# A change to a kernel

A Trainium2 kernel in raw Bass. Each change is traced through the code before it is run; then its result is given, and at the end why.

## The inputs

From the reference program:

~~~python
D_MODEL = 1024
BATCH = 1
SEQ = 1024
DEPTH = 2
N_MIXERS = 2
GRID_W = 64
N_MEM = 256
MEM_HEADS = 4
MEM_DH = 64
MEM_W = MEM_HEADS * MEM_DH
NA_HEADS = 12
NA_DH = 64
NA_W = NA_HEADS * NA_DH
WIN_H_MAX = 8
WIN_W = 16
ML_HEADS = 4
ML_DH = 192
ML_W = ML_HEADS * ML_DH
CONV_K = 5
CHUNK = 128
MIX_W = NA_W + MEM_W
N_EXPERTS = 16
N_GROUPS = 4
EXPERTS_PER_GROUP = N_EXPERTS // N_GROUPS
TOP_K = 2
D_EXPERT = 512
MOE_BLOCK = 128
ALPHA = (2 * DEPTH) ** 0.25
BETA = (8 * DEPTH) ** -0.25
LN_EPS = 1e-5
CHUNK_2 = 64
Q_BLOCK = 128
EPS = 1e-6
ROPE_THETA = 10000.0
RET_HEADS = 4
RET_HEAD_DIM = 64
RET_WIDTH = RET_HEADS * RET_HEAD_DIM
MLA_HEADS = 8
MLA_NOPE = 64
MLA_ROPE = 32
MLA_V = 64
MLA_WIDTH = MLA_HEADS * MLA_V
MLA_Q_RANK = 256
MLA_KV_RANK = 128
GLA_HEADS = 4
GLA_DK = 32
GLA_DV = 64
GLA_KWIDTH = GLA_HEADS * GLA_DK
GLA_WIDTH = GLA_HEADS * GLA_DV
GLA_GATE_RANK = 16
GLA_TAU = 16.0
MIX_WIDTH = RET_WIDTH + MLA_WIDTH + GLA_WIDTH
_drawn_inputs = setup_inputs
def setup_inputs(seed=0):
    out = dict(first_inputs(seed))
    for name, value in second_inputs(seed + 1).items():
        if name != "x":
            out[name + "_2"] = value
    return out
def setup_inputs(seed=0):
    import zlib
    import numpy as np
    out = dict(_drawn_inputs(seed))
    spreads = {}
    factors = {'mem_ln_g': 3.775,
     'mem_ln_b': 3.294,
     'na_rpb': 4.027,
     'ml_skip': 4.178,
     'norm_w_2': 6.975,
     'ada_b_2': 2.887,
     'mla_q_norm_2': 8.0,
     'w_uq_2': 2.735,
     'mla_kv_norm_2': 8.0,
     'gla_b_g2_2': 8.0,
     'gla_norm_2': 8.0,
     'final_norm_2': 2.885}
    for name, (base, spread) in spreads.items():
        noise = np.random.default_rng([zlib.crc32(name.encode()), seed]).standard_normal(out[name].shape)
        drawn = base * np.exp(spread * noise) if base else spread * noise
        out[name] = jnp.asarray(drawn.astype(out[name].dtype))
    for name, factor in factors.items():
        out[name] = (out[name] * factor).astype(out[name].dtype)
    return out
~~~

## The kernel

This version passes the check below. Parts that the changes do not touch are left out, as marked.

~~~python
from contextlib import contextmanager
import numpy as np
import concourse.bass as bass
from concourse import mybir
F32 = mybir.dt.float32
F32R = mybir.dt.float32r
I32 = mybir.dt.int32
U32 = mybir.dt.uint32
ALU = mybir.AluOpType
ACT = mybir.ActivationFunctionType
AX = mybir.AxisListType
P = 128
D = 1024
SEQ = 1024
TILES = SEQ // P
KT = D // P
BANK = 512
BANKS = 8
# ... lines 19 to 21 left out
DEPTH = 2
# ... lines 23 to 25 left out
HEAD = 64
# ... lines 27 to 29 left out
PAIRS = NA_HEADS // 2
GRID_W = 64
# ... lines 32 to 34 left out
RPB_H = 2 * WIN_H - 1
RPB_W = 2 * WIN_W - 1
KB = 1024
BASE = 16512
AT_X = 0
AT_XT = 32 * KB
AT_WORK = 64 * KB
# ... lines 42 to 44 left out
        self.io, self.mem = io, mem
# ... lines 46 to 55 left out
def stage(nc, *names):
    sems = [nc.alloc_semaphore(f"{n}_{nc.next_id()}") for n in names]
    with nc.Block() as block:
        yield block, dict(zip(names, sems))
    nc.clear_and_free_semaphores(sems)
    nc.all_engine_barrier()
# ... lines 62 to 64 left out
    def at(self, name, offset, shape, dtype=F32):
        self.n += 1
        size = int(np.prod(shape[1:])) * 4
        assert offset + size <= 207 * KB, (name, offset, size)
        return self.nc.alloc_sbuf_tensor_at(f"{name}_{self.n}", list(shape), dtype, offset=BASE + offset)
# ... lines 70 to 97 left out
    half = 32
# ... lines 99 to 113 left out
def copy_out(eng, dst, src, scale=None):
    if eng.engine == mybir.EngineType.Activation:
        return eng.activation(dst, src, ACT.Copy, scale=1.0 if scale is None else scale)
# ... lines 117 to 130 left out
def project(nc, core, chunks, slots, x, lows=None, highs=None, beside=None):
# ... lines 132 to 137 left out
        loaded = [s["weights_loaded0"], s["weights_loaded1"]]
# ... lines 139 to 143 left out
        def _(sp):
            if beside:
                beside.load(sp, s)
            for c, (view, _) in enumerate(chunks):
                if c >= 2:
                    sp.wait_ge(s["products_ready"], int(ends[c - 2]))
                sp.dma_start(slot(c), view).then_inc(loaded[c % 2], 16)
# ... lines 151 to 213 left out
        def _(act):
            if split_x:
                for high, whole in zip(x.high, x.whole):
                    act.activation(high, whole, ACT.Copy).then_inc(s["x_high"], 1)
            empty(act, 1)
    if highs is not None:
        x.split = True
def transpose_rows(nc, core, src, dst, tiles=TILES, cols=KT):
# ... lines 222 to 244 left out
        def _(dve):
            empty(dve, 0)
        @block.scalar
        def _(act):
            empty(act, 1)
def load_constants(nc, core):
    table = core.mem.at("consts", AT_CONST, [P, CONST_COLS])
    core.const_end = AT_CONST + (CONST_COLS * 4 + 63) // 64 * 64
    at = 0
    core.c = {}
    for name, v in CONSTS.items():
        core.c[name] = table[:, at:at + v.shape[1]]
# ... lines 257 to 259 left out
        def _(sp):
            sp.dma_start(table[:, :], core.io["consts"]).then_inc(s["loaded"], 16)
            sp.wait_ge(s["loaded"], 16)
def broadcast_rows(row):
    return row.rearrange("(a n) -> a n", a=1).to_broadcast([P, row.shape[0]])
# ... lines 265 to 269 left out
def memory_rows(nc, core, x):
    m = core.mem
    T = N_MEM // P
    rows = m.at("mem_rows", AT_WORK, [P, T, D])
    rowsT = m.at("mem_rowsT", AT_WORK + 8 * KB, [P, KT, N_MEM])
    gain = m.at("mem_gain", AT_WORK + 16 * KB, [P, D])
    bias = m.at("mem_bias", AT_WORK + 20 * KB, [P, D])
    stats = m.at("mem_stats", AT_WORK + 24 * KB, [P, T, 2, 6])
    mv = m.at("mem_mv", AT_WORK + 25 * KB, [P, T, 2])
    rstd = m.at("mem_rstd", AT_WORK + 26 * KB, [P, T])
    with stage(nc, "rows_loaded", "x_loaded", "steps", "variances", "deviations") as (block, s):
        @block.sync
        def _(sp):
            sp.dma_start(rows[:, :, :], core.io["mem"][0].rearrange("(t p) d -> p t d", p=P)).then_inc(s["rows_loaded"], 16)
            sp.dma_start(gain[:, :], broadcast_rows(core.io["mem_ln_g"])).then_inc(s["rows_loaded"], 16)
            sp.dma_start(bias[:, :], broadcast_rows(core.io["mem_ln_b"])).then_inc(s["rows_loaded"], 16)
            sp.dma_start(x[:, :, :], core.io["x"][0].rearrange("(t p) d -> p t d", p=P)).then_inc(s["x_loaded"], 16)
            sp.wait_ge(s["x_loaded"], 16)
        @block.scalar
        def _(act):
            act.wait_ge(s["variances"], 1)
            act.activation(rstd[:, :], mv[:, :, 1], ACT.Sqrt, bias=core.c["eps_ln"]).then_inc(s["deviations"], 1)
# ... lines 292 to 305 left out
    transpose_rows(nc, core, rows, rowsT, tiles=T)
# ... lines 307 to 319 left out
        for half in range(SEQ // BANK):
# ... lines 321 to 332 left out
    turned = core.mem.at("rpb_turned", AT_WORK, [P, PAIRS, RPB_H, GRID_W])
# ... lines 334 to 337 left out
        def _(dve):
            dve.memset(zero[0:90, :], 0.0).then_inc(s["zeroed"], 1)
            flat = "p a r c -> p (a r) c"
            for g in range(GROUPS):
                dve.wait_ge(s[f"loaded{g}"], 16 * 2 * PAIRS // GROUPS)
                dve.tensor_scalar(bias[:, pairs[g], :, :].rearrange(flat), turned[:, pairs[g], :, ::-1].rearrange(flat), -1.0, None,
                                  ALU.mult).then_inc(s["negated"], 1)
# ... lines 345 to 376 left out
def neighbourhood(nc, core, qT, kT, v, v_odd, bias, mixT):
# ... lines 378 to 394 left out
    with stage(nc, "zeroed", "rows_zeroed", "v_shifted", "outs_zeroed", "scores_ready", "biased", "probs_ready", "turned", "turned_copied", "values_ready",
               "inverted", "normed", "folded", "row_copied") as (block, s):
        @block.sync
        def _(sp):
            sp.dma_start(v_odd[0:64, 0:7, :], v[64:128, 0:7, :]).then_inc(s["v_shifted"], 16)
            sp.dma_start(v_odd[64:128, 0:7, :], v[0:64, 1:8, :]).then_inc(s["v_shifted"], 16)
            sp.wait_ge(s["zeroed"], 1)
            for b in range(pieces.shape[1]):
                sp.dma_start(pieces[:, b], zero[:, :].unsqueeze(1).to_broadcast([P, D // 256, 256])).then_inc(s["rows_zeroed"], 16)
            sp.wait_ge(s["rows_zeroed"], 16 * pieces.shape[1])
# ... lines 405 to 484 left out
        def _(act):
            for i in range(U + 4):
                if i < U:
                    act.wait_ge(s["biased"], i + 1)
                    act.activation(probs[:, i % NP, :], probs[:, i % NP, :], ACT.Exp, bias=low[:, i:i + 1], scale=-1.0,
                                   accum_out=sums[:, i:i + 1]).then_inc(s["probs_ready"], 1)
# ... lines 491 to 608 left out
def na_layer(nc, core, x):
    m = core.mem
    xT = m.at("na_xT", AT_XT, [P, KT, SEQ])
# ... lines 612 to 620 left out
    scale = -(HEAD ** -0.5)
# ... lines 622 to 636 left out
    bias = m.at("na_bias", AT_X, [P, PAIRS, RPB_H, GRID_W])
    bias_table(nc, core, bias)
    mixT = m.at("mixT", AT_XT, [P, KT, SEQ])
# ... lines 640 to 645 left out
def make_core(nc, io):
    core = Core(io, Memory(nc))
    core.psum = nc.alloc_psum_tensor("psum", [P, BANKS, BANK], F32)
    core.bank = [core.psum[:, i, :] for i in range(BANKS)]
    core.rpb_pad = nc.dram_tensor("rpb_pad", (NA_HEADS, RPB_H, 2 * GRID_W), F32, kind="Internal").ap()
    core.slot_ids = nc.dram_tensor("slot_ids", (35 * P, 1), U32, kind="Internal").ap()
    core.token_rows = nc.dram_tensor("token_rows", (SEQ, D), F32, kind="Internal").ap()
    core.expert_rows = nc.dram_tensor("expert_rows", (33 * P, D), F32, kind="Internal").ap()
    core.gate_rows = nc.dram_tensor("gate_rows", (96, 8, SEQ), F32, kind="Internal").ap()
    load_constants(nc, core)
    core.mem_kT = core.mem.at("mem_kT", core.const_end, [P, 2, N_MEM])
    core.mem_v = core.mem.at("mem_v", core.const_end + 2 * KB, [P, N_MEM // P, MEM_W])
    core.const_end += 4 * KB
    core.cos = core.mem.at("cos", core.const_end + 2 * KB, [P, TILES, 32])
    core.sin = core.mem.at("sin", core.const_end + 3 * KB, [P, TILES, 32])
    return core
N_GROUPS = 4
PER_GROUP = 4
TOP_K = 2
D_EXPERT = 512
MAX_BLOCKS = SEQ * TOP_K // P + N_EXPERTS
HT = D_EXPERT // P
class Modulation:
    WIDTH = 256
    CHUNKS = 3 * D // WIDTH
    COLUMN_CHUNKS = 2 * D // WIDTH
# ... lines 672 to 677 left out
        self.core, self.l = core, l
# ... lines 679 to 682 left out
        self.shift, self.scale = self.cols[:, 0:KT], self.cols[:, KT:2 * KT]
        self.gate = m.at("gate", core.const_end + (4 if l == 0 else -4) * KB, [P, D])
# ... lines 685 to 690 left out
        io, l = self.core.io, self.l
# ... lines 692 to 696 left out
    def load(self, eng, s, c):
        if c >= self.SLOTS:
            eng.wait_ge(s["ada_ready"], c - self.SLOTS + 1)
        view = rows_of(self.core.io["ada_w_2"][self.l])[:, :, c * self.WIDTH:(c + 1) * self.WIDTH]
# ... lines 701 to 732 left out
    def finish(self, dve, s):
        step = Steps(dve, s["mod_steps"])
        dve.wait_ge(s["ada_summed"], self.CHUNKS)
        step.mark(dve.tensor_tensor(self.gate[:, :], self.gate_banks.rearrange("p b n -> p (b n)"), self.gate[:, :], ALU.add))
        step.settle(dve.tensor_tensor(self.cols[:, :], self.col_bank, self.b_col[:, :], ALU.add))
        step.mark(dve.scalar_tensor_tensor(out=self.scale, in0=self.scale, scalar=1.0, in1=self.w_col[:, :], op0=ALU.add, op1=ALU.mult))
def residual_norm(nc, core, x, xT, gain, bias, parts, weights, source, spill, beside):
# ... lines 740 to 743 left out
    rstd = m.at("ln_rstd", top + 640, [P, TILES])
    shift = m.at("ln_shift", top + 704, [P, TILES])
    g_rows = m.at("ln_gain", AT_WORK + 104 * KB, [P, D])
# ... lines 747 to 752 left out
    with stage(nc, "vectors_loaded", "weights_loaded", "x_loaded", "products_ready", "summed", "measured", "variance_ready",
# ... lines 754 to 774 left out
        def _(pe):
# ... lines 776 to 788 left out
            for n in range(TILES * 2):
                t, k0 = n // 2, (n % 2) * 4
# ... lines 791 to 800 left out
        def _(dve):
            summed = Steps(dve, s["summed"])
            measured = Steps(dve, s["measured"])
            inverted = Steps(dve, s["inverted"])
# ... lines 805 to 836 left out
        def _(act):
            beside.activate(act, s)
            for t in range(TILES):
# ... lines 840 to 842 left out
                act.activation(x[:, t, :], x[:, t, :], ACT.Identity, bias=shift[:, t:t + 1], scale=rstd[:, t:t + 1]).then_inc(s["normed"], 1)
            for n in range(1, TILES * 2, 2):
                act.wait_ge(s["turned"], n + 1)
                act.activation(xT[:, 4:8, (n // 2) * P:(n // 2 + 1) * P],
                               core.bank[n % banks][:, :].rearrange("p (k q) -> p k q", k=4), ACT.Copy).then_inc(s["odd_emptied"], 1)
        @block.gpsimd
        def _(pool):
            for t in range(TILES):
                pool.wait_ge(s["gained"], t + 1)
                pool.tensor_tensor(x[:, t, :], x[:, t, :], b_rows[:, :], ALU.add).then_inc(s["rows_done"], 1)
def gathered_norm(nc, core, x, xT, gain, bias, experts, source, spill):
    m = core.mem
    top = core.const_end
    stats = m.at("ln_stats", top, [P, TILES, 2, 6])
    mv = m.at("ln_mv", top + 512, [P, TILES, 2])
    rstd = m.at("ln_rstd", top + 640, [P, TILES])
    shift = m.at("ln_shift", top + 704, [P, TILES])
    g_rows = m.at("ln_gain", AT_WORK + 104 * KB, [P, D])
# ... lines 861 to 870 stand in the diff
        def _(sp):
            for t in range(TILES):
                sp.dma_start(x[:, t, :], source[t * P:(t + 1) * P, :]).then_inc(loaded[t], 16)
                if t == 0:
                    sp.dma_start(g_rows[:, :], broadcast_rows(gain)).then_inc(s["vectors_loaded"], 16)
                    sp.dma_start(b_rows[:, :], broadcast_rows(bias)).then_inc(s["vectors_loaded"], 16)
            for t in range(TILES):
                sp.wait_ge(s["rows_done"], t + 1)
                sp.dma_start(spill[t * P:(t + 1) * P, :], x[:, t, :]).then_inc(s["rows_stored"], 16)
            sp.wait_ge(s["rows_stored"], 16 * TILES)
        @block.tensor
        def _(pe):
            for n in range(TILES * 2 if xT is not None else 0):
                t, k0 = n // 2, (n % 2) * 4
                if n % 2 == 0:
                    pe.wait_ge(s["rows_done"], t + 1)
                if n >= BANKS:
                    pe.wait_ge([s["even_emptied"], s["odd_emptied"]][n % 2], (n - BANKS) // 2 + 1)
# ... lines 889 to 893 left out
        def _(dve):
            summed = Steps(dve, s["summed"])
            measured = Steps(dve, s["measured"])
            inverted = Steps(dve, s["inverted"])
            shifted = Steps(dve, s["shift_ready"])
            dve.wait_ge(s["vectors_loaded"], 32)
            for i in range(TILES + TURN_LAG):
# ... lines 901 to 910 left out
                if 1 <= i <= TILES:
                    t = i - 1
                    dve.wait_ge(s["deviation_ready"], t + 1)
                    inverted.settle(dve.reciprocal(rstd[:, t:t + 1], rstd[:, t:t + 1]))
                    shifted.mark(dve.scalar_tensor_tensor(out=shift[:, t:t + 1], in0=mv[:, t, 0:1], scalar=-1.0,
                                                          in1=rstd[:, t:t + 1], op0=ALU.mult, op1=ALU.mult))
                    dve.wait_ge(s["normed"], t + 1)
                    dve.tensor_tensor(x[:, t, :], x[:, t, :], g_rows[:, :], ALU.mult).then_inc(s["gained"], 1)
                if i >= TURN_LAG and xT is not None:
                    t = i - TURN_LAG
# ... lines 921 to 931 stand in the diff
                    scale(i + 1)
                if i < TILES:
                    act.wait_ge(s["variance_ready"], i + 1)
                    act.activation(rstd[:, i:i + 1], mv[:, i, 1:2], ACT.Sqrt, bias=core.c["eps_ln"]).then_inc(s["deviation_ready"], 1)
                    act.wait_ge(s["shift_ready"], i + 1)
                    act.activation(x[:, i, :], x[:, i, :], ACT.Identity, bias=shift[:, i:i + 1], scale=rstd[:, i:i + 1]).then_inc(s["normed"], 1)
                if i >= TURN_LAG - 1 and xT is not None:
                    t = i - TURN_LAG + 1
# ... lines 940 to 945 stand in the diff
                for k in range(TOP_K):
                    pool.indirect_dma_start(out=bufs[:, t, k, :], out_offset=None, in_=core.expert_rows[:, :],
                                            in_offset=bass.IndirectOffsetOnAxis(ap=slots[:, k, t:t + 1], axis=0)
                                            ).then_inc(gathered[t], 16)
            for t in range(TILES):
                pool.wait_ge(s["gained"], t + 1)
                pool.tensor_tensor(x[:, t, :], x[:, t, :], b_rows[:, :], ALU.add).then_inc(s["rows_done"], 1)
# ... lines 953 to 970 left out
    loaded = [[nc.alloc_semaphore(f"{part}_loaded{i}_{layer}") for part in ("gate", "up", "down")] for i in range(2)]
# ... lines 972 to 1041 left out
        def _(act):
            act.wait_ge(s["logits_ready"], 1)
            act.activation(scores[:, :], b[0][:, 0:TE], ACT.Sigmoid).then_inc(s["scores_ready"], 1)
# ... lines 1045 to 1122 left out
    W = parts[0]
# ... lines 1124 to 1146 left out
    rows = m.at("e_rows", o, [P, D])
# ... lines 1148 to 1165 left out
        def _(sp):
            for e in range(1, N_EXPERTS):
                if e >= 2:
                    sp.wait_ge(s["out_ready"], end_of(sp, e - 2) * 2 + 2)
                load_expert(sp, parts, e, loaded)
# ... lines 1171 to 1333 left out
HF = ML_DH // 2
ML_TILES = ML_W // HF
# ... lines 1336 to 1338 left out
IEXP, CEXP, WEXP, FLOOR = range(4)
# ... lines 1340 to 1345 left out
    W = AT_WORK
# ... lines 1347 to 1366 left out
        project(nc, core, chunks, slots, x_parts, lows, highs, beside=Conv(core, xmT, xcT, 4 * c))
# ... lines 1368 to 1372 left out
    view = core.io["ml_w_qkv"][0].rearrange("a h (k p) e -> p (a h k) e", p=HF)
# ... lines 1374 to 1377 left out
    project(nc, core, [(view, [value_job(h, t) for h in range(ML_HEADS) for t in range(TILES)])], [wq], tiles_of(xmT))
# ... lines 1379 to 1384 left out
        for a, dst, scale in ((0, qT, None), (1, kT, k_scale)):
# ... lines 1386 to 1402 left out
    w_out = core.io["w_out"][1]
# ... lines 1404 to 1411 left out
        def _(pe):
            for n, (pairs, shape, _) in enumerate(jobs):
                if n >= BANKS:
                    pe.wait_ge(emptied[n % 2], (n - BANKS) // 2 + 1)
                ops = pairs(None)
                for k, (lhsT, rhs) in enumerate(ops):
                    mm = pe.matmul(core.bank[n % BANKS][0:shape[0], 0:shape[1]], lhsT, rhs, start=(k == 0), stop=(k == len(ops) - 1))
                mm.then_inc(s["products_ready"], 1)
# ... lines 1420 to 1425 left out
        def _(dve):
            empty(dve, 0)
        @block.scalar
        def _(act):
            empty(act, 1)
# ... lines 1431 to 1433 left out
        def _(dve):
            dve.memset(vals[:, :, :, ML_DH:ML_DH + 1], 1.0).then_inc(s["set"], 1)
            dve.wait_ge(s["set"], 1)
# ... lines 1437 to 1439 left out
        def _(act):
            for z in z_tiles:
                act.activation(z[:, :, :], z[:, :, :], ACT.Silu).then_inc(s["silu_done"], 1)
        @block.sync
        def _(sp):
            for n, z in enumerate(z_tiles):
                sp.wait_ge(s["silu_done"], n + 1)
                sp.dma_start(core.gate_rows[:, 4 * c + n, :], z[:, :, :].rearrange("p a b -> p (a b)")).then_inc(s["stored"], 16)
            sp.wait_ge(s["stored"], 16 * len(z_tiles))
# ... lines 1449 to 1451 left out
        self.core, self.xmT, self.xcT, self.first = core, xmT, xcT, first
        self.taps = core.mem.at("conv_w", core.const_end, [HF, ML_TILES, CONV_K])
        self.bias = core.mem.at("conv_b", core.const_end + 256, [HF, ML_TILES])
        self.added = 0
    def load(self, sp, s):
        io = self.core.io
        with sp.bass.allow_non_contiguous_dma(reason="a few weights a partition"):
# ... lines 1459 to 1489 left out
def ml_gates(nc, core, gates):
    m = core.mem
    o = AT_X + 24 * KB + 512
    def tile(name, cols, rows=P):
# ... lines 1494 to 1497 left out
    S = STREAMS
# ... lines 1499 to 1510 left out
    diag = tile("diag", S, S)
# ... lines 1512 to 1514 left out
    E = tile("exps", 4 * S)
    nu = tile("neg_u", S)
    nuT = tile("neg_uT", P, S)
    bank = core.bank
    c = core.c
    def col(direction, chunk):
        at = stream(direction, chunk, 0)
# ... lines 1522 to 1525 left out
        def _(sp):
            sp.dma_start(gb[:, :], broadcast_rows(core.io["ml_gate_b"][0].rearrange("g h -> (g h)"))).then_inc(s["loaded"], 16)
# ... lines 1528 to 1542 left out
        def _(act):
            act.wait_ge(s["abs_ready"], 1)
            act.activation(ab[:, :], ab[:, :], ACT.Exp, scale=-1.0).then_inc(s["exps"], 1)
            act.wait_ge(s["exps"], 1)
            act.activation(ab[:, :], ab[:, :], ACT.Ln, bias=c["ones"][:, 0:1]).then_inc(s["log_ready"], 1)
            act.wait_ge(s["exponents_ready"], 1)
            act.activation(E[:, :], E[:, :], ACT.Exp).then_inc(s["exps_ready"], 1)
# ... lines 1550 to 1576 left out
            dve.tensor_scalar(diag[:, :], c["ident"][0:S, 0:S], peak[:, 0:1], None, ALU.mult).then_inc(s["diag_ready"], 1)
# ... lines 1578 to 1601 left out
def recurrence(nc, core, h, qT, kT, keys, vals, table, hs):
    m = core.mem
    W = AT_WORK
# ... lines 1605 to 1613 left out
    bank, c, E = core.bank, core.c, table.E
    S = STREAMS
# ... lines 1616 to 1619 left out
    with stage(nc, "state_zeroed", "spread_ready", "raw_ready", "raw_copied", "masked", "decayed", "probs_ready", "kw_ready", "intra_ready",
# ... lines 1621 to 1662 left out
        def _(act):
# ... lines 1664 to 1673 left out
            for i in range(U + 1):
# ... lines 1675 to 1679 left out
                if i >= 1:
# ... lines 1681 to 1685 left out
                    act.activation(carried[:, u % 2, :], bank[2 + u % 2][:, 0:DV], ACT.Copy,
                                   scale=E[:, IEXP * S + j:IEXP * S + j + 1]).then_inc(s["carried_ready"], 1)
# ... lines 1688 to 1731 left out
def head_norm(nc, core, hs, xcT):
    m = core.mem
    W = AT_WORK
    R = TILES * ML_HEADS
    stats = m.at("hn_stats", W, [P, R, 6])
    mv = m.at("hn_mv", W + 1 * KB, [P, R, 2])
    rstd = m.at("hn_rstd", W + 2 * KB, [P, R])
    gain = m.at("hn_gain", W + 3 * KB, [HF, ML_TILES])
    skip = m.at("hn_skip", W + 4 * KB, [HF, ML_TILES])
    zT = m.at("hn_z", AT_XT, [HF, ML_TILES, SEQ])
    bank = core.bank
    with stage(nc, "loaded", "gates_loaded", "stats_ready", "variances_ready", "deviations_ready", "inverted", "tile_normed", "turned", "skipped",
               "added", "gated") as (block, s):
        @block.sync
        def _(sp):
            with nc.allow_non_contiguous_dma(reason="a few weights a partition"):
                sp.dma_start(gain[:, :], columns_of(core.io["ml_norm_g"][0])).then_inc(s["loaded"], 16)
                sp.dma_start(skip[:, :], columns_of(core.io["ml_skip"][0])).then_inc(s["loaded"], 16)
            sp.dma_start(zT[:, :, :], core.gate_rows[:, :, :]).then_inc(s["gates_loaded"], 16)
# ... lines 1751 to 1762 left out
        def _(act):
            act.wait_ge(s["variances_ready"], R)
            act.activation(rstd[:, :], mv[:, :, 1], ACT.Sqrt, bias=core.c["eps_ln"]).then_inc(s["deviations_ready"], 1)
            act.wait_ge(s["loaded"], 32)
            for f in range(ML_TILES):
                act.activation(xcT[:, f, :], xcT[:, f, :], ACT.Copy, scale=skip[:, f:f + 1]).then_inc(s["skipped"], 1)
# ... lines 1769 to 1794 left out
                    dve.tensor_tensor(xcT[:, f, :], xcT[:, f, :], zT[:, f, :], ALU.mult).then_inc(s["gated"], 1)
# ... lines 1796 to 1803 left out
GLA_DK = 32
# ... lines 1805 to 1820 left out
def rope_tables(nc, core):
# ... lines 1822 to 1830 left out
    with stage(nc, "loaded", "steps", "angles_ready", "tables_ready") as (block, s):
        @block.sync
        def _(sp):
            with nc.allow_non_contiguous_dma(reason="one position a partition"):
                sp.dma_start(posi[:, :], core.io["positions_2"][0].rearrange("(t p) -> p t", p=P)).then_inc(s["loaded"], 16)
# ... lines 1836 to 1855 left out
            dve.engine_nop().then_inc(s["angles_ready"], 1)
        @block.scalar
        def _(act):
# ... lines 1859 to 1900 stand in the diff
                for k in range(4):
                    ins = dve.tensor_scalar(xT[:, k, t * P:(t + 1) * P], core.bank[n % BANKS][:, k * P:(k + 1) * P],
                                            scale[:, k:k + 1], shift[:, k:k + 1], ALU.mult, ALU.add)
                ins.then_inc(s["even_emptied"], 1)
        @block.scalar
        def _(act):
            for n in range(1, 2 * TILES, 2):
                t = n // 2
                act.wait_ge(s["turned"], n + 1)
                for k in range(4):
                    ins = act.activation(xT[:, 4 + k, t * P:(t + 1) * P], core.bank[n % BANKS][:, k * P:(k + 1) * P], ACT.Identity,
                                         scale=scale[:, 4 + k:5 + k], bias=shift[:, 4 + k:5 + k])
                ins.then_inc(s["odd_emptied"], 1)
# ... lines 1914 to 1921 left out
def gated_heads(nc, core, y, z, heads, gain=None):
    m = core.mem
    W = heads * HEAD
# ... lines 1925 to 1931 left out
            def _(sp):
                sp.dma_start(gr[:, :], broadcast_rows(gain)).then_inc(s["loaded"], 16)
        @block.scalar
        def _(act):
            for t in range(TILES):
                act.activation(sq[:, t, :], y[:, t, :], ACT.Square).then_inc(s["squares_ready"], 1)
            act.activation(z, z, ACT.Silu).then_inc(s["silu_done"], 1)
            act.wait_ge(s["sums_ready"], 1)
            act.activation(ms[:, :], ms[:, :], ACT.Sqrt, bias=core.c["eps_rms"], scale=1.0 / HEAD).then_inc(s["roots_ready"], 1)
# ... lines 1941 to 1955 left out
def retention(nc, core, qk, v, out):
    m = core.mem
    W = AT_WORK
# ... lines 1959 to 1962 left out
        def _(dve):
            step = Steps(dve, s["steps"])
            heads = qk[:, :, :].rearrange("p t (h d) -> p t h d", h=8)
            shape = [P, TILES, 8, 32]
            rotate(step, heads[:, :, :, 0:32], heads[:, :, :, 32:64], core.cos[:, :, :].unsqueeze(2).to_broadcast(shape),
                   core.sin[:, :, :].unsqueeze(2).to_broadcast(shape), [t[:, :, :, :] for t in tmp])
    transpose_rows(nc, core, qk, qkT, cols=4)
# ... lines 1970 to 1972 left out
    scaled = m.at("ret_scaled", W + 23 * KB, [P, 2, HEAD])
    carried = m.at("ret_carried", W + 24 * KB, [P, 2, 2, 2, HEAD])
    bank, c = core.bank, core.c
    k_of = qk[:, :, RET_W:2 * RET_W]
    with stage(nc, "state_ready", "kw_ready", "raw_ready", "probs_ready", "intra_ready", "update_ready", "inter_ready", "scaled_ready",
# ... lines 1978 to 2015 left out
        def _(pool):
            for u in range(TILES - 1):
                if u >= 2:
                    pool.wait_ge(s["update_ready"], u - 1)
                pool.tensor_tensor(kw[:, u % 2, :].rearrange("p (h d) -> p h d", h=RET_HEADS),
                                   k_of[:, u, :].rearrange("p (h d) -> p h d", h=RET_HEADS),
                                   c["ret_k"].unsqueeze(2).to_broadcast([P, RET_HEADS, HEAD]), ALU.mult).then_inc(s["kw_ready"], 1)
        @block.scalar
        def _(act):
            for u in range(TILES):
# ... lines 2026 to 2028 left out
                for h in range(RET_HEADS):
                    ins = act.activation(carried[:, u % 2, h // 2, h % 2, :], bank[4 + h % 2][:, (h // 2) * HEAD:(h // 2 + 1) * HEAD], ACT.Copy,
                                         scale=c["ret_q"][:, h:h + 1])
# ... lines 2032 to 2058 left out
    W = AT_WORK
    bank, c = core.bank, core.c
# ... lines 2061 to 2076 left out
        def _(sp):
            sp.dma_start(w2[:, :], core.io["gla_w_g2_2"][l]).then_inc(s["loaded"], 16)
            sp.dma_start(b2[:, :], broadcast_rows(core.io["gla_b_g2_2"][l])).then_inc(s["loaded"], 16)
# ... lines 2080 to 2187 left out
        def _(act):
            for g in range(GROUPS):
                act.wait_ge(s["inter_ready"], g + 1)
                act.activation(out[:, 2 * g:2 * g + 2, :], bank[4 + g % 2][:, :].rearrange("p (i e) -> p i e", i=2), ACT.Copy).then_inc(s["inter_copied"], 1)
# ... lines 2192 to 2220 left out
def latent_attention(nc, core, l, m1, mz, out):
    m = core.mem
    W = AT_WORK
# ... lines 2224 to 2239 left out
        def _(sp):
            sp.dma_start(w_uq[:, :, :], rows_of(core.io["w_uq_2"][l])).then_inc(s["loaded"], 16)
            sp.dma_start(w_ukv[:, :], core.io["w_ukv_2"][l]).then_inc(s["loaded"], 16)
            with nc.allow_non_contiguous_dma(reason="a few weights a partition"):
                sp.dma_start(qn[:, :], core.io["mla_q_norm_2"][l].rearrange("(k p) -> p k", p=P)).then_inc(s["loaded"], 16)
                sp.dma_start(kn[:, :], core.io["mla_kv_norm_2"][l].rearrange("(p a) -> p a", a=1)).then_inc(s["loaded"], 16)
            sp.wait_ge(s["loaded"], 64)
        @block.scalar
        def _(act):
            act.activation(sq[:, :, :], m1[:, :, 0:lat], ACT.Square).then_inc(s["squares_ready"], 1)
            act.wait_ge(s["sums_ready"], 1)
            for n, rank in enumerate((Q_RANK, KV_RANK)):
                ins = act.activation(ms[:, n, :], ms[:, n, :], ACT.Sqrt, bias=c["eps_rms"], scale=1.0 / rank)
            ins.then_inc(s["roots_ready"], 1)
# ... lines 2254 to 2268 left out
        def _(pe):
            for n in range(6):
                k, half = divmod(n, 2)
                for i in range(4):
                    mm = pe.transpose(core.bank[n][:, i * P:(i + 1) * P], m1[:, 4 * half + i, k * P:(k + 1) * P], c["ident"])
                mm.then_inc(s["turned"], 1)
# ... lines 2275 to 2282 left out
        def _(dve):
            empty(dve, 0)
        @block.scalar
        def _(act):
            empty(act, 1)
    jobs = []
    for t in range(TILES):
        for half in range(2):
# ... lines 2291 to 2298 left out
        for half in range(2):
# ... lines 2300 to 2307 left out
        def _(pe):
            for t in range(TILES):
                mm = pe.transpose(core.bank[t // 4][0:ROPE, (t % 4) * P:(t % 4 + 1) * P], m1[:, t, lat:lat + ROPE], c["ident"])
            mm.then_inc(s["turned"], 1)
        @block.scalar
        def _(act):
            act.wait_ge(s["turned"], 1)
            for h in range(MLA_HEADS):
                act.activation(kT[NOPE:MLA_QK, h, :].rearrange("p (b n) -> p b n", b=2), core.psum[0:ROPE, 0:2, :], ACT.Copy).then_inc(s["copied"], 1)
        @block.vector
        def _(dve):
            step = Steps(dve, s["steps"])
            heads = Q[:, :, :].rearrange("p t (h d) -> p t h d", h=MLA_HEADS)
            shape = [P, TILES, MLA_HEADS, 16]
            rotate(step, heads[:, :, :, NOPE:NOPE + 16], heads[:, :, :, NOPE + 16:MLA_QK], cos16.unsqueeze(2).to_broadcast(shape),
                   sin16.unsqueeze(2).to_broadcast(shape), [t[:, :, :, :] for t in rot])
# ... lines 2324 to 2336 left out
    with stage(nc, "q_turned", "q_copied", "scores_ready", "lows_ready", "probs_ready", "turned", "copied0", "copied1", "values_ready",
# ... lines 2338 to 2421 left out
            dve.tensor_tensor(out, out, mz[:, :, :], ALU.mult).then_inc(s["gated"], 1)
        @block.scalar
        def _(act):
            act.activation(mz[:, :, :], mz[:, :, :], ACT.Silu).then_inc(s["silu_done"], 1)
            for n in range(U + 1):
                if n < U:
# ... lines 2428 to 2430 left out
                    if n >= 2:
                        act.wait_ge(s["turned"], n - 1)
                    act.activation(probs[:, n % 2, 0:cols], s_pair[n % 2].rearrange("p b n -> p (b n)")[:, 0:cols], ACT.Exp,
                                   bias=low[:, n:n + 1], scale=-1.0, accum_out=sums[:, n:n + 1]).then_inc(s["probs_ready"], 1)
                if n >= 1:
                    u = n - 1
                    h, i = units[u]
                    act.wait_ge(s["turned"], u + 1)
                    if i < 4:
                        act.sem_inc(s["copied1"], 1)
                        continue
# ... lines 2442 to 2448 stand in the diff
    mod = core.modulations[l]
    modulated_rows(nc, core, x, xT, mod.scale, mod.shift)
    x_parts = Halves(tiles_of(xT), tiles_of(m.at("s_x_low", AT_XT, [P, KT, SEQ], F32R)), tiles_of(m.at("s_x_high", AT_X, [P, KT, SEQ], F32R)))
# ... lines 2452 to 2472 left out
    x = m.at("s_x", AT_X, [P, TILES, D])
    r_qk, r_vz, m1, mz, g1, g2 = tiles
    mix = m.at("s_mix", AT_XT, [P, TILES, D])
    retention(nc, core, r_qk, r_vz[:, :, 0:RET_W], mix[:, :, 0:RET_W])
    gated_heads(nc, core, mix[:, :, 0:RET_W], r_vz[:, :, RET_W:], RET_HEADS)
    gated_linear(nc, core, l, g1, g2, mix[:, :, MIX_GLA:])
    gated_heads(nc, core, mix[:, :, MIX_GLA:], g2[:, :, GATE_RANK:], GLA_HEADS, core.io["gla_norm_2"][l])
    latent_attention(nc, core, l, m1, mz, mix[:, :, MIX_MLA:MIX_GLA])
# ... lines 2481 to 2489 stand in the diff
    mix_low = m.at("gr_mix_low", W, [P, KT, SEQ], F32R)
    mix_high = m.at("gr_mix_high", AT_XT, [P, KT, SEQ], F32R)
    w_low = m.at("gr_w_low", W + 32 * KB, [P, KT, D], F32R)
# ... lines 2493 to 2505 stand in the diff
                sp.wait_ge(s["stored"], 16 * TILES)
        @block.tensor
        def _(pe):
            for n in range(2 * TILES):
                t, half = divmod(n, 2)
                rows_, cols = slice(t * P, (t + 1) * P), slice(half * BANK, (half + 1) * BANK)
                if n >= BANKS:
                    pe.wait_ge(s["gated"], n - BANKS + 1)
                for k in range(KT):
                    if n == 0:
                        pe.wait_ge(s["high_ready"], 2 * k + 2)
                    pe.matmul(core.bank[n % BANKS], mix_high[:, k, rows_], w_high[:, k, cols], start=(k == 0), stop=False)
                for k in range(KT):
                    if n == 0:
                        pe.wait_ge(s["low_ready"], 2 * k + 2)
                    pe.matmul(core.bank[n % BANKS], mix_high[:, k, rows_], w_low[:, k, cols], start=False, stop=False)
                    mm = pe.matmul(core.bank[n % BANKS], mix_low[:, k, rows_], w_high[:, k, cols], start=False, stop=(k == KT - 1))
                mm.then_inc(s["products_ready"], 1)
        @block.scalar
        def _(act):
            for k in range(KT):
                act.activation(mix_high[:, k, :], mixT[:, k, :], ACT.Copy).then_inc(s["high_ready"], 1)
# ... lines 2528 to 2533 stand in the diff
                dve.wait_ge(s["high_ready"], 2 * k + 1)
                leave_low(dve, mix_low[:, k, :], mixT[:, k, :], mix_high[:, k, :]).then_inc(s["low_ready"], 1)
# ... lines 2536 to 2542 stand in the diff
                dve.wait_ge(s["products_ready"], n + 1)
                if n >= 2:
                    dve.wait_ge(s["added"], n - 1)
# ... lines 2546 to 2572 stand in the diff
    x = m.at("x", AT_X, [P, TILES, D])
    memory_rows(nc, core, x)
    mixT = na_layer(nc, core, x)
    xT = m.at("xT", AT_XT, [P, KT, SEQ])
    w_out = m.at("w_out", AT_WORK, [P, KT, D])
    residual_norm(nc, core, x, xT, io["ln_g"][0, 0], io["ln_b"][0, 0], [(mixT[:, k, :], w_out[:, k, :]) for k in range(KT)],
                  [(rows_of(io["w_out"][0]), w_out[:, :, :])], io["x"][0], core.token_rows, core.modulations[0])
    experts = moe(nc, core, 0, x, xT)
# ... lines 2581 to 2583 left out
    experts = moe(nc, core, 1, x, xT)
    gathered_norm(nc, core, x, None, io["ln_g"][1, 1], io["ln_b"][1, 1], experts, core.token_rows, core.token_rows)
    return x
def build_program(nc, io, out):
    core = make_core(nc, io)
    out_stored = nc.alloc_semaphore("out_stored")
    rope_tables(nc, core)
# ... lines 2591 to 2598 stand in the diff
    nc = bacc.Bacc("TRN2", target_bir_lowering=False, num_devices=1)
    arrays, io = {}, {}
    inputs["na_rpb"] = inputs["na_rpb"][..., ::-1]
    for name, a in {**inputs, "consts": const_table()}.items():
        a = np.ascontiguousarray(a)
        arrays[f"in_{name}"] = a
        io[name] = nc.dram_tensor(f"in_{name}", a.shape, mybir.dt.from_np(a.dtype), kind="ExternalInput").ap()
# ... lines 2606 to 2609 left out
~~~

## The check

Each version is built for the chip and then run in the instruction-level simulator with its race detector on. The run must end, and the outputs must be finite and agree with the reference within bounds. A version can fail by a data race, a semaphore race, a deadlock, NaN or inf, wrong values, a read of memory that it has not written, or a refusal by the build. The simulator fills memory that was never written with NaN and refuses most reads of bytes that still belong to an earlier tile.

## Change 1, to the kernel above

~~~diff
--- before.py
+++ after.py
@@ -861,10 +861,12 @@
     b_rows = m.at("ln_bias", AT_WORK + 108 * KB, [P, D])
     slots, w, bufs = experts
     TURN_LAG = 3
+    rms = rms_tile(core)
+    junk = m.at("rms_junk", AT_WORK + 112 * KB, [P, D])
     with stage(nc, "vectors_loaded", *[f"x_loaded{t}" for t in range(TILES)],
                *[f"rows_gathered{t}" for t in range(TILES)], "scaled", "summed", "measured", "variance_ready",
                "deviation_ready", "inverted", "shift_ready", "normed", "gained", "rows_done", "rows_stored",
-               "turned", "even_emptied", "odd_emptied") as (block, s):
+               "turned", "even_emptied", "odd_emptied", "squared", "root_ready", "rms_ready") as (block, s):
         loaded = [s[f"x_loaded{t}"] for t in range(TILES)]
         gathered = [s[f"rows_gathered{t}"] for t in range(TILES)]
         @block.sync
@@ -921,11 +923,19 @@
                     dve.wait_ge(s["turned"], 2 * t + 1)
                     dve.tensor_copy(xT[:, 0:4, t * P:(t + 1) * P],
                                     core.bank[2 * t % BANKS][:, :].rearrange("p (k q) -> p k q", k=4)).then_inc(s["even_emptied"], 1)
+            if xT is None:
+                dve.wait_ge(s["root_ready"], 1)
+                dve.reciprocal(rms[:, :], rms[:, :]).then_inc(s["rms_ready"], 1)
         @block.scalar
         def _(act):
             def scale(t):
                 act.wait_ge(loaded[t], 16)
                 act.activation(x[:, t, :], x[:, t, :], ACT.Copy, scale=ALPHA).then_inc(s["scaled"], 1)
+            def square(t):
+                act.wait_ge(s["rows_done"], t + 1)
+                if t >= 1:
+                    act.wait_ge(s["squared"], t)
+                act.activation(junk[:, :], x[:, t, :], ACT.Square, accum_out=rms[:, t:t + 1]).then_inc(s["squared"], 1)
             scale(0)
             for i in range(TILES + TURN_LAG - 1):
                 if i + 1 < TILES:
@@ -940,6 +950,11 @@
                     act.wait_ge(s["turned"], 2 * t + 2)
                     act.activation(xT[:, 4:8, t * P:(t + 1) * P],
                                    core.bank[(2 * t + 1) % BANKS][:, :].rearrange("p (k q) -> p k q", k=4), ACT.Copy).then_inc(s["odd_emptied"], 1)
+                elif i >= TURN_LAG - 1:
+                    square(i - TURN_LAG + 1)
+            if xT is None:
+                act.wait_ge(s["squared"], TILES)
+                act.activation(rms[:, :], rms[:, :], ACT.Sqrt, bias=core.c["eps_rms"], scale=1.0 / D).then_inc(s["root_ready"], 1)
         @block.gpsimd
         def _(pool):
             for t in range(TILES):
@@ -1859,42 +1874,28 @@
             act.wait_ge(s["angles_ready"], 1)
             act.activation(core.sin[:, :, :], ang[:, :, :], ACT.Sin)
             act.activation(core.cos[:, :, :], turns[:, :, :], ACT.Sin).then_inc(s["tables_ready"], 1)
-def rms_of_rows(nc, core, x, rstd, junk):
-    with stage(nc, "squared", "root_ready", "inverted") as (block, s):
-        @block.scalar
-        def _(act):
-            for t in range(TILES):
-                act.activation(junk[:, t % 2, :], x[:, t, :], ACT.Square, accum_out=rstd[:, t:t + 1]).then_inc(s["squared"], 1)
-                act.wait_ge(s["squared"], t + 1)
-            act.activation(rstd[:, :], rstd[:, :], ACT.Sqrt, bias=core.c["eps_rms"], scale=1.0 / D).then_inc(s["root_ready"], 1)
-        @block.vector
-        def _(dve):
-            dve.wait_ge(s["root_ready"], 1)
-            dve.reciprocal(rstd[:, :], rstd[:, :]).then_inc(s["inverted"], 1)
+def rms_tile(core):
+    return core.mem.at("rstd", core.const_end + 768, [P, TILES])
 def modulated_rows(nc, core, x, xT, scale, shift):
     m = core.mem
-    rows = m.at("normed_rows", AT_WORK, [P, 2, D])
-    rstd = m.at("rstd", core.const_end, [P, TILES])
-    rms_of_rows(nc, core, x, rstd, rows)
-    with stage(nc, "rows_ready", "turned", "even_emptied", "odd_emptied") as (block, s):
-        @block.gpsimd
-        def _(pool):
-            for t in range(TILES):
-                if t >= 2:
-                    pool.wait_ge(s["turned"], 2 * t - 2)
-                pool.tensor_scalar(rows[:, t % 2, :], x[:, t, :], rstd[:, t:t + 1], None, ALU.mult).then_inc(s["rows_ready"], 1)
+    rstd = rms_tile(core)
+    diag = m.at("rstd_diag", AT_WORK, [P, TILES, P])
+    with stage(nc, "diag_ready", "turned", "even_emptied", "odd_emptied") as (block, s):
         @block.tensor
         def _(pe):
             for n in range(2 * TILES):
                 t, k0 = n // 2, (n % 2) * 4
-                pe.wait_ge(s["rows_ready"], t + 1)
+                pe.wait_ge(s["diag_ready"], t + 1)
                 if n >= BANKS:
                     pe.wait_ge([s["even_emptied"], s["odd_emptied"]][n % 2], (n - BANKS) // 2 + 1)
                 for k in range(4):
-                    mm = pe.transpose(core.bank[n % BANKS][:, k * P:(k + 1) * P], rows[:, t % 2, (k0 + k) * P:(k0 + k + 1) * P], core.c["ident"])
+                    mm = pe.matmul(core.bank[n % BANKS][:, k * P:(k + 1) * P], x[:, t, (k0 + k) * P:(k0 + k + 1) * P], diag[:, t, :],
+                                   start=True, stop=True)
                 mm.then_inc(s["turned"], 1)
         @block.vector
         def _(dve):
+            for t in range(TILES):
+                dve.tensor_scalar(diag[:, t, :], core.c["ident"], rstd[:, t:t + 1], None, ALU.mult).then_inc(s["diag_ready"], 1)
             for n in range(0, 2 * TILES, 2):
                 t = n // 2
                 dve.wait_ge(s["turned"], n + 1)
@@ -2442,7 +2443,7 @@
                     if u >= 2:
                         act.wait_ge(s["values_ready"], u - 1)
                     act.activation(probsT[:, u % 2, BANK:(i + 1) * P], t_bank[1][:, 0:(i - 3) * P], ACT.Copy).then_inc(s["copied1"], 1)
-def second_layer(nc, core, l, x):
+def second_layer(nc, core, l, x, final=None):
     m = core.mem
     W = AT_WORK
     xT = m.at("s_xT", AT_XT, [P, KT, SEQ])
@@ -2481,9 +2482,8 @@
     mixT = m.at("s_mixT", W, [P, KT, SEQ])
     w_out = m.at("s_w_out", W + 32 * KB, [P, KT, D])
     transpose_rows(nc, core, mix, mixT)
-    gated_residual(nc, core, x, mixT, w_out, core.io["w_out_2"][l], mod.gate, spill=l < DEPTH - 1)
-    return x
-def gated_residual(nc, core, x, mixT, w_out, w_dram, gate, spill):
+    gated_residual(nc, core, x, mixT, w_out, core.io["w_out_2"][l], mod.gate, final)
+def gated_residual(nc, core, x, mixT, w_out, w_dram, gate, final):
     m = core.mem
     W = AT_WORK
     tmp = m.at("gr_tmp", W + 64 * KB, [P, 2, BANK])
@@ -2493,13 +2493,25 @@
     w_high = m.at("gr_w_high", W + 72 * KB, [P, KT, D], F32R)
     rows = core.token_rows.rearrange("(t p) d -> p t d", p=P)
     HALF = KT // 2
-    with stage(nc, "weights_loaded0", "weights_loaded1", "x_loaded", "high_ready", "low_ready", "products_ready", "gated", "added", "stored") as (block, s):
+    g_rows = m.at("final_gain", W + 104 * KB, [P, D])
+    junk = m.at("rms_junk", W + 108 * KB, [P, D])
+    rms = rms_tile(core)
+    out, out_gain, out_stored = final or (None, None, None)
+    with stage(nc, "weights_loaded0", "weights_loaded1", "x_loaded", "high_ready", "low_ready", "products_ready", "gated", "added", "stored",
+               "gain_loaded", "squared", "root_ready", "rms_ready", "scaled") as (block, s):
         @block.sync
         def _(sp):
             for g in range(2):
                 sp.dma_start(w_out[:, g * HALF:(g + 1) * HALF, :], rows_of(w_dram)[:, g * HALF:(g + 1) * HALF, :]).then_inc(s[f"weights_loaded{g}"], 16)
             sp.dma_start(x[:, :, :], rows).then_inc(s["x_loaded"], 16)
-            if spill:
+            if final:
+                sp.dma_start(g_rows[:, :], broadcast_rows(out_gain)).then_inc(s["gain_loaded"], 16)
+                view = out.rearrange("(t p) d -> p t d", p=P)
+                for t in range(TILES):
+                    sp.wait_ge(s["scaled"], t + 1)
+                    sp.dma_start(view[:, t, :], x[:, t, :]).then_inc(out_stored, 16)
+                sp.wait_ge(out_stored, 16 * TILES)
+            else:
                 for t in range(TILES):
                     sp.wait_ge(s["added"], 2 * t + 2)
                     sp.dma_start(rows[:, t, :], x[:, t, :]).then_inc(s["stored"], 16)
@@ -2528,6 +2540,17 @@
                 if k % HALF == 0:
                     act.wait_ge(s[f"weights_loaded{k // HALF}"], 16)
                 act.activation(w_high[:, k, :], w_out[:, k, :], ACT.Copy).then_inc(s["high_ready"], 1)
+            for t in range(TILES):
+                act.wait_ge(s["added"], 2 * t + 2)
+                if t >= 1:
+                    act.wait_ge(s["squared"], t)
+                act.activation(junk[:, :], x[:, t, :], ACT.Square, accum_out=rms[:, t:t + 1]).then_inc(s["squared"], 1)
+                if final:
+                    act.wait_ge(s["squared"], t + 1)
+                    act.activation(rms[:, t:t + 1], rms[:, t:t + 1], ACT.Sqrt, bias=core.c["eps_rms"], scale=1.0 / D).then_inc(s["root_ready"], 1)
+            if not final:
+                act.wait_ge(s["squared"], TILES)
+                act.activation(rms[:, :], rms[:, :], ACT.Sqrt, bias=core.c["eps_rms"], scale=1.0 / D).then_inc(s["root_ready"], 1)
         @block.vector
         def _(dve):
             for k in range(KT):
@@ -2536,7 +2559,15 @@
                 dve.wait_ge(s[f"weights_loaded{k // HALF}"], 16)
                 dve.wait_ge(s["high_ready"], 2 * k + 2)
                 leave_low(dve, w_low[:, k, :], w_out[:, k, :], w_high[:, k, :]).then_inc(s["low_ready"], 1)
+            def finish(t):
+                dve.wait_ge(s["root_ready"], t + 1)
+                dve.reciprocal(rms[:, t:t + 1], rms[:, t:t + 1]).then_inc(s["rms_ready"], 1)
+                dve.wait_ge(s["rms_ready"], t + 1)
+                dve.scalar_tensor_tensor(out=x[:, t, :], in0=x[:, t, :], scalar=rms[:, t:t + 1], in1=g_rows[:, :],
+                                         op0=ALU.mult, op1=ALU.mult).then_inc(s["scaled"], 1)
             dve.wait_ge(s["x_loaded"], 16)
+            if final:
+                dve.wait_ge(s["gain_loaded"], 16)
             for n in range(2 * TILES):
                 t, half = divmod(n, 2)
                 cols = slice(half * BANK, (half + 1) * BANK)
@@ -2546,27 +2577,13 @@
                 dve.tensor_tensor(tmp[:, n % 2, :], core.bank[n % BANKS], gate[:, cols], ALU.mult).then_inc(s["gated"], 1)
                 dve.wait_ge(s["gated"], n + 1)
                 dve.tensor_tensor(x[:, t, cols], x[:, t, cols], tmp[:, n % 2, :], ALU.add).then_inc(s["added"], 1)
-def final_rows(nc, core, x, out, gain, s_out):
-    m = core.mem
-    junk = m.at("final_junk", AT_WORK, [P, 2, D])
-    rstd = m.at("final_rstd", core.const_end, [P, TILES])
-    g_rows = m.at("final_gain", AT_WORK + 8 * KB, [P, D])
-    rms_of_rows(nc, core, x, rstd, junk)
-    view = out.rearrange("(t p) d -> p t d", p=P)
-    with stage(nc, "loaded", "scaled") as (block, s):
-        @block.sync
-        def _(sp):
-            sp.dma_start(g_rows[:, :], broadcast_rows(gain)).then_inc(s["loaded"], 16)
-            for t in range(TILES):
-                sp.wait_ge(s["scaled"], t + 1)
-                sp.dma_start(view[:, t, :], x[:, t, :]).then_inc(s_out, 16)
-            sp.wait_ge(s_out, 16 * TILES)
-        @block.vector
-        def _(dve):
-            dve.wait_ge(s["loaded"], 16)
-            for t in range(TILES):
-                dve.scalar_tensor_tensor(out=x[:, t, :], in0=x[:, t, :], scalar=rstd[:, t:t + 1], in1=g_rows[:, :],
-                                         op0=ALU.mult, op1=ALU.mult).then_inc(s["scaled"], 1)
+                if final and half == 0 and t >= 1:
+                    finish(t - 1)
+            if final:
+                finish(TILES - 1)
+            else:
+                dve.wait_ge(s["root_ready"], 1)
+                dve.reciprocal(rms[:, :], rms[:, :]).then_inc(s["rms_ready"], 1)
 def first_block(nc, core):
     m = core.mem
     io = core.io
@@ -2591,8 +2608,7 @@
     core.modulations = [Modulation(core, l) for l in range(DEPTH)]
     x = first_block(nc, core)
     for l in range(DEPTH):
-        x = second_layer(nc, core, l, x)
-    final_rows(nc, core, x, out, io["final_norm_2"], out_stored)
+        second_layer(nc, core, l, x, (out, io["final_norm_2"], out_stored) if l == DEPTH - 1 else None)
 def kernel(**inputs):
     import concourse.bacc as bacc
     from concourse.bass_utils import run_bass_kernel_spmd
~~~

### Trace

**Step 1. Hunks in order.**
- `gathered_norm`, setup: adds `rms = rms_tile(core)`, `junk` at AT_WORK+112 KB, and semaphores `squared`, `root_ready`, `rms_ready`.
- `gathered_norm`, engines: with `xT is None`, Vector adds a reciprocal of `rms`. Scalar adds `square(t)` and a Sqrt.
- `rms_of_rows` is removed. `rms_tile` gives [P, 8] at const_end+768.
- `modulated_rows`: the Pool scaling and two-slot `rows` are gone. `diag` [P, 8, 128] at AT_WORK is added, and PE multiplies `x` by `diag`.
- `second_layer`: gains `final` and returns nothing.
- `gated_residual`: `g_rows` at W+104 KB, `junk` at W+108 KB, five semaphores, row sums on Scalar, `finish(t)` on Vector, output stores on sync.
- `final_rows` is removed, and `build_program` no longer rebinds `x`.

**Step 2. Can the Scalar loop of `gathered_norm` deadlock?** TURN_LAG is 3, so `i` runs 0 to 9 and `square` gets t = 0 to 7 at i = 2 to 9.
- i = 2: `scale(3)`, variance 3, shift_ready 3, norm of tile 2, then `square(0)` waits rows_done 1.
- That needs gained 1, issued by Vector at its i = 1 after normed 1, which Scalar gave at i = 0.
- Middle, i = 5: `square(3)` needs rows_done 4, hence gained 4 at Vector's i = 4 and normed 4 from Scalar's i = 3.
- Last, i = 9: `square(7)` needs rows_done 8, hence normed 8 from Scalar's i = 7.

Every dependence points backwards, so there is no cycle from these additions.

**Step 3. Orders inside that pass.** `junk` is rewritten each trip, and `act.wait_ge(s["squared"], t)` puts the previous Square's completion first. `x[:, t, :]` is last written by Pool's add, and `rows_done` orders Square behind it. The spill DMA only reads the same row. The Sqrt waits `squared` = 8, and Vector's reciprocal waits `root_ready` = 1. With `xT` present, neither branch runs and the new semaphores stay at 0. Each has one producing engine, so no foreign increment can meet a wait.

**Step 4. Bytes of `rms` and `junk`.** `ln_stats` takes 8·2·6·4 = 384 bytes from const_end, `ln_mv` 64 bytes from 512, `ln_rstd` 32 from 640, and `ln_shift` 32 from 704 to 736. `rms` takes 768 to 800, clear of them. The cos table starts at +2 KB and layer 0's gate at +4 KB. `junk` spans AT_WORK+112 to 116 KB, past `b_rows`, which ends at 112. The placements of AT_CONST, of `slots`, `w` and `bufs`, and of the modulation columns are left out. Nothing printed shows an overlap.

**Step 5. Does the `diag` product give the same result?** `pe.matmul(bank, x[:, t, cols], diag[:, t, :])` has K = 128 token partitions and M = N = 128. As lhsT.T @ rhs, element (m, n) is the sum over k of x[k, m]·diag[k, n]. `diag` is the identity times `rstd` per partition, so this is x[n, m]·rstd[n], the scaled transpose. Both operands are F32 in SBUF. The output is 128 F32 columns in one bank.

Could four `start=True` products in one bank spoil each other? The Trainium skill's PSUM page states that the first-matmul flag clears written bits over the bank and leaves data alone. Each product is a whole group on its own columns and nothing accumulates later, so the three earlier pieces remain.

**Step 6. Waits lost with Pool.** The removed Pool waits on `turned` protected the two-slot `rows`. `diag` has eight separate slots, each written once. Vector writes all eight with `diag_ready` reaching 8, then begins emptying. PE for n = 0 waits diag_ready 1, for n = 8 diag_ready 5 and even_emptied 1, and for n = 15 diag_ready 8 and odd_emptied 4. Vector's eight scalings wait for nothing in this stage, so PE cannot hold them up. `x` and `rstd` were finished in an earlier stage, which ends with `nc.all_engine_barrier()`.

**Step 7. Are `rms` bytes written before `modulated_rows` reads them?** Layer 0: `first_block` ends with `gathered_norm(..., None, ...)`, whose reciprocal leaves the inverse roots at +768. Layer 1: layer 0's `gated_residual` writes all eight columns in the `not final` branches. The reader makes a fresh handle with `rms_tile(core)`, of the same offset, shape and dtype. Its bytes were written through an earlier handle. The printed `at` computes a fixed address, and no allocation printed between writer and reader covers those bytes. Whether handle identity matters to the read check is not something the printed code decides; by address, the data is initialised.

**Step 8. The dropped return.** For l = 1, `x` is now the handle from `first_block`, at AT_X with shape [P, 8, 1024]. Layer 0 left its rows through `s_x`, also at AT_X with the same shape. By address these are the same updated rows. The value is right, with the same reliance on aliasing as step 7.

**Step 9. `gated_residual`, space and layer 0.** `w_high` covers W+72 to W+104 KB, `g_rows` 104 to 108, `junk` 108 to 112, and `tmp` 64 to 68, so they are disjoint. Scalar's Square of tile 0 waits `added` = 2, tile 3 waits 8, and tile 7 waits 16. Vector's adds arrive in n order with completion increments. Scalar reaches this loop after all of its high copies, on which PE depends, so those cannot be blocked by it. The `rows` store is concurrent with Square, and both only read. Vector then waits `root_ready` = 1, reached after `squared` = 8.

**Step 10. `gated_residual`, final layer.** At n = 2 Vector adds half of tile 1 and calls `finish(0)`. This waits root_ready 1, which needs added 2, given at n = 1. At n = 8 `finish(3)` needs added 8, given at n = 7. After n = 15, `finish(7)` needs added 16. Scalar's Sqrt on column t waits squared t+1, and Vector's reciprocal waits root_ready t+1. The row multiply waits rms_ready t+1, covering the same-engine scalar read. Square has finished with `x[:, t, :]` before the in-place multiply, since the Sqrt followed it. Columns of `rms` touched concurrently are distinct 4-byte words.

**Step 11. Output stores.** `g_rows` has its own semaphore at 16, waited by Vector. Each output DMA waits scaled t+1. `out_stored` is waited only at its total, 128, so interleaved partial increments cannot satisfy it early. Layer 0 passes `None` and never touches `out_gain`.

**Step 12. Weighing.** Schedules, arithmetic, operand kinds and visible ranges hold. The riskiest new access is the read of `rstd` in `modulated_rows` through a new handle, together with `x` under its old one. It is closed by the fixed offset in `return core.mem.at("rstd", core.const_end + 768, [P, TILES])` and the reciprocal writing those bytes beforehand. The remaining doubt is handle ownership and the unseen neighbours of +768 and AT_WORK+112 KB. The forecast is a pass.

Verdict before the run: it passes the check (chance of passing: 77 in 100).

### Result

The version read memory that it had not written, or went out of bounds.

~~~text
RuntimeError: Attempt to read data for sbuf tensor rstd_323_27504 (id: 328) accessed memory that's potentially conflicting with
  - rstd_320_27132 (line 69, 
~~~

## Trying a fix

The message, cut after "(line 69,", refuses a read through rstd_323 because the bytes still belong to rstd_320. Counting calls of `at` backwards from 323: `s_xT` is 322, `rms_junk` in `gathered_norm` is 321, so 320 is the `rms_tile(core)` handle whose reciprocal wrote the roots. `modulated_rows` calls `rms_tile` again and reads the same address as 323, never having written through it. The line `return core.mem.at("rstd", core.const_end + 768, [P, TILES])` set this off; step 7's argument by address fails. The repair must give writers and reader one handle, so the function caches it and every caller is served. The dropped `return x` repeats the slip: layer 1 would read the `first_block` handle over rows written through `s_x`. That handle must be returned and rebound.

~~~diff
--- before.py
+++ after.py
@@ -1876,5 +1876,7 @@
             act.activation(core.cos[:, :, :], turns[:, :, :], ACT.Sin).then_inc(s["tables_ready"], 1)
 def rms_tile(core):
-    return core.mem.at("rstd", core.const_end + 768, [P, TILES])
+    if not hasattr(core, "rms"):
+        core.rms = core.mem.at("rstd", core.const_end + 768, [P, TILES])
+    return core.rms
 def modulated_rows(nc, core, x, xT, scale, shift):
     m = core.mem
@@ -2484,4 +2486,5 @@
     transpose_rows(nc, core, mix, mixT)
     gated_residual(nc, core, x, mixT, w_out, core.io["w_out_2"][l], mod.gate, final)
+    return x
 def gated_residual(nc, core, x, mixT, w_out, w_dram, gate, final):
     m = core.mem
@@ -2609,5 +2612,5 @@
     x = first_block(nc, core)
     for l in range(DEPTH):
-        second_layer(nc, core, l, x, (out, io["final_norm_2"], out_stored) if l == DEPTH - 1 else None)
+        x = second_layer(nc, core, l, x, (out, io["final_norm_2"], out_stored) if l == DEPTH - 1 else None)
 def kernel(**inputs):
     import concourse.bacc as bacc
~~~

Every write and read of the roots now goes through one handle, and layer 1 reads `x` through the `s_x` handle that layer 0 wrote. An older handle may be written again after others used its bytes, as `x` already is after `na_bias`. No space or semaphore count changes. What remains is a fault that the early stop hid: an unseen neighbour of +768, for instance the modulation columns, or an order inside `gated_residual`. A pass is likely. Chance of passing: 82 in 100.

The patched version passed the check.

The run confirms that one handle for the roots, together with the returned `x`, passes the check. No run tested `return x` alone, so its need is argued, not proven. The patch only quiets the check; the same addresses are written and read in the same order as before, and nothing of the change is given up. The patched version was not run on a chip. The message's own words are "potentially conflicting with", and ownership is the reading given to them.

## Why change 1 failed

The rule comes from the stated check: most reads of bytes that still belong to an earlier tile, made through another handle, are refused. Before the change, `modulated_rows` and `final_rows` each passed their own `rstd` to `rms_of_rows` and then read that handle, and `return x` handed on the newest `x`. A chip has only addresses, and `nc.all_engine_barrier()` closes the writer's stage, so by the printed code it reads the intended values (not run).

On a chip. Only the checker objects to this; by the code and the pages no harm to the result on a chip follows (not run).

The trace in hindsight. Step 7 went wrong. It had the fault in hand: "Its bytes were written through an earlier handle." It then said "no allocation printed between writer and reader covers those bytes", which leaves out the reader's own `rstd`, allocated on those bytes after the write and before the read. It left open whether "handle identity matters to the read check", though the stated check refuses most reads of bytes that still belong to an earlier tile, and `at` visibly calls `alloc_sbuf_tensor_at` on every call.

Step 8 treated `x` in the same way. It noticed the dropped return and passed it as "the same updated rows". The removed lines `return x` and `x = second_layer(nc, core, l, x)` show that the passing kernel handed on the newest handle; the patched version restores both, though no run tried them separately.

Step 12 named the right access as riskiest but closed it with the fixed offset, which is what makes the two handles conflict. The semaphore counts in steps 2, 6, 9 and 10 recount correctly.

To carry over. When a change carries data from one function to a later one through a fixed SBUF address, check that writer and reader use the same allocated handle. A helper that allocates on each call, or a dropped return of the newest handle, can make this simulator refuse the read even though the address matches.
